# A change to a kernel

A Trainium2 kernel in raw Bass. Each change is traced through the code before it is run; then its result is given, and at the end why.

## The inputs

From the reference program:

~~~python
D_MODEL = 1024
BATCH = 1
SEQ = 512
DEPTH = 1
GRID_W = 64
CTX_LEN = 256
FF_HALF = 2816
F_GROUPS = 4
F_GROUP_DIM = 128
F_WIDTH = F_GROUPS * F_GROUP_DIM
M_HEADS = 4
M_HEAD_DIM = 256
M_WIDTH = M_HEADS * M_HEAD_DIM
CONV_K = 3
CHUNK = 128
N_ADA = 9
EPS = 1e-6
COL_F = 0
COL_Q = COL_F + F_WIDTH
COL_K = COL_Q + M_WIDTH
COL_V = COL_K + M_WIDTH
COL_O = COL_V + M_WIDTH
COL_GATES = COL_O + M_WIDTH
COL_BR = COL_GATES + 4 * M_HEADS
IN_WIDTH = COL_BR + 2 * D_MODEL
DN_HEADS = 8
DN_HEAD_DIM = 128
DN_DIM = DN_HEADS * DN_HEAD_DIM
DN_CHUNK = 64
CONV_WIDTH = 4
SGU_GROUPS = 8
SGU_GROUP_DIM = 128
SGU_DIM = SGU_GROUPS * SGU_GROUP_DIM
SGU_CHUNK = 128
N_GROUPS = 4
EXPERTS_PER_GROUP = 4
N_EXPERTS = N_GROUPS * EXPERTS_PER_GROUP
TOP_K_IN_GROUP = 2
EXPERT_FF = 256
DEEPNORM_ALPHA = (2.0 * DEPTH) ** 0.25
DEEPNORM_BETA = (8.0 * DEPTH) ** -0.25
LN_EPS = 1e-5
NORM_EPS = 1e-6
PROJ_SIZES = (3 * DN_DIM, DN_DIM, DN_HEADS, DN_HEADS, 2 * SGU_DIM, D_MODEL, D_MODEL)
def setup_inputs(seed=0):
    out = dict(first_inputs(seed))
    for name, value in second_inputs(seed + 1).items():
        if name != "x":
            out[name + "_2"] = value
    return out
def setup_inputs(seed=0):
    import zlib
    import numpy as np
    out = dict(_drawn_inputs(seed))
    spreads = {}
    factors = {'conv_b': 36.957,
     'head_g': 2.782,
     'sgu_ln_g_2': 5.486,
     'sgu_ln_b_2': 30.532,
     'router_group_b_2': 6.702,
     'router_expert_b_2': 29.398,
     'ln2_b_2': 2.851,
     'dn_norm_g_2': 2.803,
     'spatial_b_2': 2.76}
    for name, (base, spread) in spreads.items():
        noise = np.random.default_rng([zlib.crc32(name.encode()), seed]).standard_normal(out[name].shape)
        drawn = base * np.exp(spread * noise) if base else spread * noise
        out[name] = __import__('jax').numpy.asarray(drawn.astype(out[name].dtype))
    for name, factor in factors.items():
        out[name] = (out[name] * factor).astype(out[name].dtype)
    return out
~~~

## The kernel

This version passes the check below. Parts that the changes do not touch are left out, as marked.

~~~python
import numpy as np
import concourse.bass as bass
from concourse import mybir
F32 = mybir.dt.float32
F32R = mybir.dt.float32r
ALU = mybir.AluOpType
ACT = mybir.ActivationFunctionType
ds = bass.ds
P = 128
D = 1024
KT = D // P
T = 512
TC = 256
# ... lines 14 to 17 left out
MH = 4
DH = 256
NCH = T // P
NCC = TC // P
DNH = 8
NE = 16
# ... lines 24 to 26 left out
NBLK = 7
NSTAT = 4
EPG = NE // 4
NSTEP = NBLK * EPG
REC = D + 8
RING_RAW, RING_W = 6, 6
# ... lines 33 to 39 left out
TMP = CONST + 4608
MAIN = TMP + 5 * W * 4 + 1024
# ... lines 42 to 46 left out
PARAM_AT = {}
# ... lines 48 to 58 left out
START = {}
# ... lines 60 to 69 left out
    def sem(self, name):
        s = self.nc.alloc_semaphore(f"{self.name}_{name}")
        self.used.append(s)
        return s
# ... lines 74 to 86 left out
        lo, hi = max(a, at), min(b, at + n)
# ... lines 88 to 103 left out
    sp, e.loaded_upto = (e.loaded_upto, min(upto + 2, NSLOTS)), max(e.loaded_upto, min(upto + 2, NSLOTS))
# ... lines 105 to 135 left out
def pe_feature_major(e, p, kt, ntile, xh, xl, ctx, between=None, ready=None):
    done = None
# ... lines 138 to 145 left out
        done = three_pass(e, e.bank[2 * p + n][:, :], e.whi[p][:, at:at + P], e.wlo[p][:, at:at + P],
                          xh[:, k, 0:T], xl[:, k, 0:T], k == 0, k == kt - 1)
    if ctx:
        for n in range(ntile):
            for k in range(kt):
                at = (n * kt + k) * P
                done = three_pass(e, e.bank[4 + p][:, n * TC:(n + 1) * TC], e.whi[p][:, at:at + P],
                                  e.wlo[p][:, at:at + P], xh[:, k, T:W], xl[:, k, T:W], k == 0, k == kt - 1)
    return done
def pe_token_major(e, p, ncol, xh, xl, ctx):
    done = None
    for t in range(NCH + (NCC if ctx else 0)):
        bank = e.bank[2 * p + t // 2] if t < NCH else e.bank[4 + p]
        out = bank[:, (t % 2) * ncol:(t % 2 + 1) * ncol]
        for k in range(KT):
            col = slice(k * ncol, (k + 1) * ncol)
            tok = slice(t * P, (t + 1) * P)
            e.nc.tensor.matmul(out, xh[:, k, tok], e.whi[p][:, col], start=k == 0, stop=False)
            e.nc.tensor.matmul(out, xh[:, k, tok], e.wlo[p][:, col], start=False, stop=False)
            done = e.nc.tensor.matmul(out, xl[:, k, tok], e.whi[p][:, col], start=False, stop=k == KT - 1)
# ... lines 166 to 174 left out
        self.e, self.st = e, Stage(e, "cond")
# ... lines 176 to 180 left out
        self.used, self.parted, self.turned, self.mixed, self.chain = (
            self.st.sem(n) for n in ("used", "parted", "turned", "mixed", "chain"))
# ... lines 183 to 201 left out
        e, V = self.e, self.e.nc.vector
# ... lines 203 to 249 left out
def prologue(e):
    st = Stage(e, "ada")
# ... lines 252 to 257 left out
    params_in, x_in, used, parted, turned, silu, ones_set, consts_set, chain = (
        st.sem(n) for n in ("params_in", "x_in", "used", "parted", "turned", "silu", "ones_set", "consts_set", "chain"))
# ... lines 260 to 323 left out
        st.sem(n) for n in ("squared", "summed", "mean_ready", "std_ready", "rstd_ready"))
# ... lines 325 to 376 left out
        self.e, self.st, self.w, self.y, self.uh, self.ul = e, Stage(e, name), w, y, uh, ul
        self.acc, self.post, self.pre, self.store = acc, post, pre, store
# ... lines 379 to 481 left out
def ffn(e, name, up, down, w, htiles, uh, ul, y, hid_at, front=None, late_load=None, cond=None):
    st = Stage(e, name)
# ... lines 484 to 493 left out
    with nc.Block() as block:
# ... lines 495 to 515 left out
        def _(pe):
            if front is not None:
                front.pe(pe)
            for half in range(2):
# ... lines 520 to 537 left out
                d0, d1 = START[f"{down}{half}"]
# ... lines 539 to 673 left out
        for st in r.stages:
            st.close()
def project_1(e, uh, ul, K, Q, V, XF, bias_tok, front, rows):
    st = Stage(e, "proj")
# ... lines 678 to 688 left out
    with nc.Block() as block:
# ... lines 690 to 702 left out
        def _(pe):
# ... lines 704 to 718 left out
            x0, x1 = START["wxf"]
# ... lines 720 to 756 left out
        def _(dve):
            front.dve(dve)
            def conv(w, conv_at, m0):
                def body(nm, i, p, g, ih, gh):
                    dve.wait_ge(e.acc_free, g + 1)
                    for n in range(2):
# ... lines 763 to 771 left out
                        for c, _ in parts_of(w):
                            lo, hi = c.start, c.stop
# ... lines 774 to 777 left out
                        for c, _ in parts_of(w):
                            lo, hi = c.start, c.stop
# ... lines 780 to 802 left out
            x0, x1 = START["wxf"]
# ... lines 804 to 818 left out
class ScanRows:
    def __init__(self, e, GR, LF, B, RM, ZERO, MP, GC, AE):
        self.e, self.st = e, Stage(e, "rows")
# ... lines 822 to 837 left out
    def link(self, dve, ins):
        self.linked += 1
        ins.then_inc(self.chain, 1)
        dve.wait_ge(self.chain, self.linked)
    def dve_gates(self, dve):
        nc, R, link = self.e.nc, 36, self.link
# ... lines 844 to 847 left out
        nc, R, link = self.e.nc, 36, self.link
# ... lines 849 to 861 left out
        nc, link, walk = self.e.nc, self.link, self.walk
# ... lines 863 to 874 left out
    def dve_rows(self, dve):
        B, RM = self.B, self.RM
        self.e.nc.vector.scalar_tensor_tensor(B[:, :], B[:, :], -1.0, RM[:, :], ALU.mult, ALU.subtract
                                              ).then_inc(self.rows_ready, 1)
# ... lines 879 to 881 left out
        for m, (rows, bank, at) in enumerate(((self.LF, 6, 0), (self.B, 6, n * R), (self.GR, 7, 0))):
# ... lines 883 to 894 left out
def scan(e, Q, K, V, C, S, HT, RM, LF, GC, AE, DEC, SEL, MASK, tnum_at):
    st = Stage(e, "scan")
# ... lines 897 to 907 left out
    W1, WM = (st.sb(n, [P, MH, P], TMP + m * 2048) for m, n in enumerate(("w1", "wm")))
# ... lines 909 to 912 left out
    sel_in, zeroed, dec_psum, dec_ready, turned, kept, bc_done, w1_done, wm_done, sw_done, kw_done, num_done, inter_done, aged, upd_done,         c_done, t_done, rd_done, h_first, h_scaled, h_again, chain = (
# ... lines 914 to 927 left out
    with nc.Block() as block:
# ... lines 929 to 934 left out
        def _(pe):
            def turn(n):
                kind, c, m = turns[n]
# ... lines 938 to 1003 left out
        def _(act):
            def keep(n):
                kind, c, m = turns[n]
# ... lines 1007 to 1082 left out
        def _(dve):
            done = [0]
            def link(ins):
                done[0] += 1
                ins.then_inc(chain, 1)
                dve.wait_ge(chain, done[0])
# ... lines 1089 to 1153 left out
class TurnGate:
    def __init__(self, e, name, x, heads, rstd, gain, gate, oh, ol, factor=None):
        self.e, self.st, self.heads, self.wide, self.factor = e, Stage(e, name), heads, D // heads, factor
# ... lines 1157 to 1161 left out
        self.chain, self.ms_ready, self.sd_ready, self.scaled, self.turned, self.v_ready, self.hi_ready, self.lo_ready = (
            self.st.sem(n) for n in ("chain", "ms_ready", "sd_ready", "scaled", "turned", "v_ready", "hi_ready",
                                     "lo_ready"))
    def dve_norm(self, dve):
        nc, done = self.e.nc, [0]
        def link(ins):
            done[0] += 1
            ins.then_inc(self.chain, 1)
            dve.wait_ge(self.chain, done[0])
# ... lines 1171 to 1180 left out
        ins = nc.vector.tensor_tensor(self.ms[:, :], self.ms[:, :], self.mv[:, :, 1], ALU.add)
        if f is not None:
            link(ins)
            link(nc.vector.tensor_tensor(self.ms[:, :], self.ms[:, :], f, ALU.mult))
            ins = nc.vector.tensor_tensor(self.ms[:, :], self.ms[:, :], f, ALU.mult)
# ... lines 1186 to 1228 left out
    st = Stage(e, "four")
# ... lines 1230 to 1235 left out
        st.sem(n) for n in ("const_in", "ab_psum", "ab_ready", "y_psum", "y_ready", "hi_ready", "lo_ready", "u_in"))
# ... lines 1237 to 1319 left out
    st = Stage(e, seg + "_s")
# ... lines 1321 to 1355 left out
    st = Stage(e, seg)
# ... lines 1357 to 1385 left out
class DeltaRows:
    def __init__(self, e, GR, R, SEL, COL, GL, at):
        self.e, self.st, self.GR, self.R, self.SEL, self.COL, self.GL = e, Stage(e, "drows"), GR, R, SEL, COL, GL
# ... lines 1389 to 1398 left out
    def act_rows(self, act):
        nc, e, R, x, t1, t2, H = self.e.nc, self.e, self.R, self.x, self.t1, self.t2, DNH
        db, al = PARAM_AT["dt_bias"], PARAM_AT["a_log"]
# ... lines 1402 to 1417 left out
    def dve_rows(self, dve):
        nc, R, x, t1, zero = self.e.nc, self.R, self.x, self.t1, self.zero
        done = [0]
        def link(ins):
            done[0] += 1
            ins.then_inc(self.chain, 1)
            dve.wait_ge(self.chain, done[0])
        dve.wait_ge(self.sel_in, 16)
        link(nc.vector.memset(zero[:, :], 0.0))
        dve.wait_ge(self.ln_ready, 1)
        link(nc.vector.scalar_tensor_tensor(x[:, :], x[:, :], 0.0, t1[:, :], ALU.max, ALU.add))
        link(nc.vector.tensor_scalar(x[:, :], x[:, :], self.ea[:, 0:1], -1.0, ALU.mult, ALU.mult))
        for c in range(NCH):
            cc = slice(c * P, (c + 1) * P)
            last = nc.vector.tensor_tensor_scan(R[:, 0, cc], zero[:, cc], x[:, cc], 0.0, ALU.add, ALU.add)
        last.then_inc(self.g_ready, 1)
        dve.wait_ge(self.g_ready, 1)
        for c in range(NCH):
            cc = slice(c * P, (c + 1) * P)
            last = nc.vector.tensor_scalar(x[:, cc], R[:, 0, cc], R[:, 0, (c + 1) * P - 1:(c + 1) * P], -1.0,
                                           ALU.subtract, ALU.mult)
        last.then_inc(self.kd_pre, 1)
# ... lines 1440 to 1460 left out
def project_2(e, xh, xl, QF, KF, KT_, VT, GR, RQ, CN, CK, front, rows, at):
    st = Stage(e, "proj2")
# ... lines 1463 to 1467 left out
    con_done, tap_done, silu_done, spilled, turned, kept, squared, r2_done, rr_done, chain = (
        st.sem(n) for n in ("con_done", "tap_done", "silu_done", "spilled", "turned", "kept", "squared", "r2_done",
                            "rr_done", "chain"))
# ... lines 1471 to 1480 left out
    with nc.Block() as block:
# ... lines 1482 to 1570 left out
        def _(dve):
            front.dve(dve)
            done = [0]
            def link(ins):
                done[0] += 1
                ins.then_inc(chain, 1)
                dve.wait_ge(chain, done[0])
# ... lines 1578 to 1618 left out
def delta(e, QF, KF, KT_, VT, R, SEL, COL, CN, CK, GL, LMASK, DMASK, area):
    st = Stage(e, "delta")
# ... lines 1621 to 1629 left out
    N, X, XT = ([halves(f"{n}{r}") for r in range(2)] for n in ("n", "x", "xt"))
# ... lines 1631 to 1633 left out
    EA, EB = half("ea"), half("eb")
# ... lines 1635 to 1656 left out
    with nc.Block() as block:
# ... lines 1658 to 1663 left out
        def _(pe):
# ... lines 1665 to 1685 left out
            def first_turn(c, x):
                wait(pe, "x1", 2 * c + x + 1)
# ... lines 1688 to 1787 left out
        def _(act):
            def decay(c, x):
                wait(act, "dec", 2 * c + x + 1)
                nc.scalar.activation(EA[:, :], EA[:, :], ACT.Exp)
                nc.scalar.activation(EB[:, :], EB[:, :], ACT.Exp, scale=-1.0).then_inc(s["dec_exp"], 1)
# ... lines 1793 to 1801 left out
            def turn(c, m, x):
                wait(act, "t_psum", tstep(c, m, x) + 1)
                wait(act, "xy_psum", step(c, m, x) + 1)
                nc.scalar.activation(X[c % 2][x][:, :], e.bank[x][:, :], ACT.Copy).then_inc(s["x_ready"], 1)
# ... lines 1806 to 1849 left out
        def _(pool):
# ... lines 1851 to 1858 left out
            def lowest(c, x):
# ... lines 1860 to 1862 left out
                nc.gpsimd.tensor_tensor(four(X[c % 2][x]), four(N[c % 2][x]), mask(0), ALU.mult).then_inc(s["l0"], 1)
# ... lines 1864 to 1890 left out
        def _(dve):
# ... lines 1892 to 1914 left out
            def unit(c, x):
                wait(dve, "l0", 2 * c + x + 1)
                nc.vector.scalar_tensor_tensor(four(X[c % 2][x]), four(X[c % 2][x]), -1.0,
                                               e.ident[:, :].unsqueeze(1).to_broadcast([P, 4, P]),
                                               ALU.mult, ALU.add).then_inc(s["x1"], 1)
# ... lines 1920 to 1964 left out
def sgu_project(e, xh, xl, VT, LNP, UG):
    st = Stage(e, "sguv")
# ... lines 1967 to 1969 left out
    rs = st.sb("rs", [P, NCH], TMP + 320)
    nrm = [st.sb(f"nrm{r}", [P, D], TMP + 1024 + r * D * 4) for r in range(2)]
    ln_in, gelu_done, var_ready, std_ready, chain = (st.sem(n) for n in ("ln_in", "gelu_done", "var_ready", "std_ready",
# ... lines 1973 to 1976 left out
    with nc.Block() as block:
# ... lines 1978 to 1996 left out
        def _(act):
# ... lines 1998 to 2006 left out
            nc.scalar.activation(rs[:, :], mv[:, :, 1], ACT.Sqrt, bias=e.eps[:, 1:2]).then_inc(std_ready, 1)
# ... lines 2008 to 2014 left out
        def _(dve):
            done = [0]
            def link(ins):
                done[0] += 1
                ins.then_inc(chain, 1)
                dve.wait_ge(chain, done[0])
# ... lines 2021 to 2037 left out
class Spatial:
    def __init__(self, e, VT, UG, WS, SB, gh, gl):
        self.e, self.st = e, Stage(e, "spat")
# ... lines 2041 to 2045 left out
        self.ws_in, self.w_ready, self.mixed, self.t_ready, self.v_ready, self.hi_ready, self.lo_ready = (
            self.st.sem(n) for n in ("ws_in", "w_ready", "mixed", "t_ready", "v_ready", "hi_ready", "lo_ready"))
# ... lines 2048 to 2093 left out
class OutRows:
    def __init__(self, e, yh, yl, X, XR, LN1, at):
        self.e, self.st, self.yh, self.yl, self.ready = e, Stage(e, "late"), yh, yl, None
        self.X, self.XR, self.LN1 = X, XR, LN1
        self.a, self.b = START["w_out2"]
        sb = self.st.sb
        self.hi, self.lo = (sb(n, [P, 2, T], TMP + 8192 + m * 4096, F32R) for m, n in enumerate(("xth", "xtl")))
# ... lines 2101 to 2104 left out
        self.sd, self.rs = sb("sd", [P, NCH], at + 5920), sb("rs", [P, NCH], at + 5952)
        self.MC = sb("mc", [P, NCH, 32], at + 5984)
        self.res_in, self.rw_in, self.ln_in, self.res_turned, self.res_rows, self.rwh_ready, self.rwl_ready, \
            self.gw_ready, self.const_psum, self.turned, self.hi_ready, self.lo_ready, self.routed, self.mv_ready, \
            self.sd_ready, self.chain, self.half_row, self.row_ready = (self.st.sem(n) for n in (
# ... lines 2110 to 2120 left out
    def sp_second(self, sp):
        self.ready(sp, KT - 1)
        sp.dma_start(self.LN1[:, :], self.e.dram["ln1_rows"]).then_inc(self.ln_in, 16)
# ... lines 2124 to 2144 left out
    def pe(self, pe):
        nc, e = self.e.nc, self.e
        def product(p, t, k):
            out = e.bank[2 * p + t // 2][:, (t % 2) * 256:(t % 2 + 1) * 256]
            col, tok = slice(k * 256, (k + 1) * 256), slice(t * P, (t + 1) * P)
# ... lines 2150 to 2163 left out
        def route(i):
# ... lines 2165 to 2167 left out
            for t in range(NCH):
                out, tok = e.bank[6][:, (NCH * i + t) * 32:(NCH * i + t + 1) * 32], slice(t * P, (t + 1) * P)
# ... lines 2170 to 2221 left out
    def dve_slots(self, dve):
# ... lines 2223 to 2232 left out
        for i in range(self.b - self.a):
# ... lines 2234 to 2238 left out
            for t in range(NCH):
                last = nc.vector.tensor_tensor(self.X[:, t, cols], self.X[:, t, cols],
# ... lines 2241 to 2243 left out
            for t in range(NCH):
                last = nc.vector.bn_stats(self.stats[:, t, i, :], self.X[:, t, cols])
# ... lines 2246 to 2250 left out
    def link(self, dve, ins):
        self.linked += 1
        ins.then_inc(self.chain, 1)
        dve.wait_ge(self.chain, self.linked)
    def dve_low(self, dve, i):
        if i:
            dve.wait_ge(self.routed, i)
        for n in range(2):
            dve.wait_ge(self.hi_ready, 2 * i + n + 1)
# ... lines 2260 to 2266 stand in the diff
        each = lambda x: x.unsqueeze(2).to_broadcast([P, NCH, 32])
        dve.wait_ge(self.const_psum, 1)
        link(nc.vector.tensor_copy(self.CC[:, 0, :], e.bank[7][:, 0:32]))
        link(nc.vector.tensor_tensor(self.CC[:, 1, :], e.bank[7][:, 32:64], self.RB[:, :], ALU.add))
        dve.wait_ge(self.mv_ready, 1)
# ... lines 2272 to 2293 stand in the diff
        self.tok, self.dest, self.gsel = tok, dest, gsel
        off = [TMP + 4096]
        def small(n, *dims):
            t = self.st.sb(n, [P] + list(dims), off[0])
            off[0] += (int(np.prod(dims)) * 4 + 31) // 32 * 32
            return t
        self.PRI, self.BASE0 = small("pri", 4), small("base0", 4)
        self.LG, self.EX, self.M1, self.EQ, self.MG, self.IN, self.TM, self.MA, self.MB, self.M2, self.ED, self.SM, \
            self.GP, self.W1, self.W2, self.CI = (small(n, NCH, c) for n, c in (
# ... lines 2303 to 2317 stand in the diff
        sp.dma_start(self.BASE0[:, :], d["group_base"]).then_inc(self.const_in, 16)
        sp.dma_start(self.TRI[:, :], d["before"]).then_inc(self.const_in, 16)
        sp.dma_start(self.tok[:, :, D:REC], d["rec_tail"]).then_inc(self.const_in, 16)
    def pe_count(self, pe):
        nc, e = self.e.nc, self.e
# ... lines 2323 to 2329 stand in the diff
        act.wait_ge(self.e1_pre, 1)
        nc.scalar.activation(self.EX[:, :, :], self.TM[:, :, :], ACT.Exp).then_inc(self.e1_ready, 1)
    def act_second(self, act):
        act.wait_ge(self.e2_pre, 1)
        self.e.nc.scalar.activation(self.ED[:, :, :], self.SM[:, :, :], ACT.Exp).then_inc(self.e2_ready, 1)
    def pool(self, pool, xs, scattered):
        nc = self.e.nc
        pool.wait_ge(self.dest_ready, 1)
        pool.wait_ge(self.rec_ready, 1)
        for t in range(NCH):
            pool.wait_ge(self.late.row_ready, t + 1)
            nc.gpsimd.indirect_dma_start(out=xs, out_offset=bass.IndirectOffsetOnAxis(ap=self.dest[:, t:t + 1], axis=0),
                                         in_=self.tok[:, t, :], in_offset=None).then_inc(scattered, 16)
    def dve(self, dve):
        e, nc = self.e, self.e.nc
        done = [0]
        V = nc.vector
        AX = mybir.AxisListType.X
        def link(ins):
            done[0] += 1
            ins.then_inc(self.chain, 1)
            dve.wait_ge(self.chain, done[0])
        def wide(x, n=4):
            return x.to_broadcast([P, NCH, n])
        def every(x):
            return x[:, 0, :].unsqueeze(1).to_broadcast([P, NCH, 4])
        EQ, MG, MA, MB, M1, M2, IN, TM, GP, EX, ED, SM, W1, W2, CI, LG = (
            self.EQ, self.MG, self.MA, self.MB, self.M1, self.M2, self.IN, self.TM, self.GP, self.EX, self.ED, self.SM,
            self.W1, self.W2, self.CI, self.LG)
        pri = self.PRI[:, :].unsqueeze(1).to_broadcast([P, NCH, 4])
        def first_max(out, logits, top, last_sem=None):
            link(V.tensor_tensor(EQ[:, :, :], logits, wide(top[:, :, :]), ALU.is_equal))
            link(V.tensor_tensor(EQ[:, :, :], EQ[:, :, :], pri, ALU.mult))
            link(V.tensor_reduce(M2[:, :, :], EQ[:, :, :], AX, ALU.max))
            if last_sem is None:
                link(V.tensor_tensor(out[:, :, :], EQ[:, :, :], wide(M2[:, :, :]), ALU.is_equal))
            else:
# ... lines 2367 to 2434 stand in the diff
    I32, U32 = mybir.dt.int32, mybir.dt.uint32
    tok = st.sb("tok", [P, NCH, REC], MAIN + 81920)
    XB = [st.sb(f"xb{r}", [P, REC], MAIN + 98432 + r * REC * 4) for r in range(2)]
    raw = [st.sb(f"raw{r}", [P, 2048], MAIN + 32768 + r * 8192) for r in range(RING_RAW)]
    w_at = [BASE, BASE + 16384, BASE + 32768, MAIN, MAIN + 114944, MAIN + 81920]
    wh = [st.sb(f"wh{r}", [P, 2048], w_at[r], F32R) for r in range(RING_W)]
    wl = [st.sb(f"wl{r}", [P, 2048], w_at[r] + 8192, F32R) for r in range(RING_W)]
# ... lines 2442 to 2447 left out
    dest = st.sb("dest", [P, NCH], MAIN + 139520, U32)
    gsel = st.sb("gsel", [P, 3], MAIN + 139552, I32)
# ... lines 2450 to 2452 left out
    rs = [st.sb(f"rs{r}", [P, 1], MAIN + 139840 + r * 32) for r in range(2)]
    sd = [st.sb(f"sd{r}", [P, 1], MAIN + 139904 + r * 32) for r in range(2)]
    route = Grouping(e, late, tok, dest, gsel)
    landed = [st.sem(f"landed{r}") for r in range(RING_RAW)]
    xb_in = [st.sem(f"xb_in{r}") for r in range(2)]
    out_done = [st.sem(f"out_done{r}") for r in range(2)]
    init_done, scattered, lnp_in, hi_done, lo_done, pe_slot, silu_done, gate_done, pe_turn, hh_done, hl_done, \
        x_turn, xh_done, xs_ready, evac_done, stat_done, mv_done, sd_done, rs_done, rows_done, gain_done, y_done = (
            st.sem(n) for n in ("init_done", "scattered", "lnp_in", "hi_done", "lo_done", "pe_slot",
# ... lines 2462 to 2465 left out
    for x in range(NSTEP):
        order += [("A", x), ("B", x)] + ([("D", x - 1)] if x else [])
    order.append(("D", NSTEP - 1))
    slot = {key: s for s, key in enumerate(order)}
    def lo_ready(eng, s):
        eng.wait_ge(lo_done, s + 1)
    sp_span, pool_span = feed_ahead(e, late.b)
    with nc.Block() as block:
        @block.sync
        def _(sp):
            products_sp(e, sp, lead, (sp_span[0], late.a + 1))
            late.sp_first(sp)
            feed_sp(e, sp, (late.a + 1, sp_span[1]))
            late.sp_second(sp)
            route.sp(sp)
            sp.dma_start(e.dram["xs"], e.dram["moe_init"]).then_inc(init_done, 16)
            group = [None] * 3
            for s, (kind, x) in enumerate(order):
                b, j = x // EPG, 3 * (x % EPG) + "ABD".index(kind)
                if s == RING_RAW:
                    sp.wait_ge(scattered, 16 * NCH)
                    sp.dma_start(XB[0][:, :], e.dram["xs"][0:P, :]).then_inc(xb_in[0], 16)
                if s == RING_RAW + 2:
                    sp.dma_start(XB[1][:, :], e.dram["xs"][P:2 * P, :]).then_inc(xb_in[1], 16)
                if kind == "A" and x % EPG == 0 and b >= 2:
                    sp.wait_ge(evac_done, b - 1)
                    sp.wait_ge(rows_done, b - 1)
                    sp.dma_start(XB[b % 2][:, :], e.dram["xs"][b * P:(b + 1) * P, :]).then_inc(xb_in[b % 2], 16)
                if s >= RING_RAW:
                    lo_ready(sp, s - RING_RAW)
                elif s == 4:
                    sp.wait_ge(late.res_rows, 2 * NCH)
                if s == 12:
                    sp.dma_start(LNP[:, :], e.dram["ln2_rows"]).then_inc(lnp_in, 16)
                if b < NSTAT:
# ... lines 2501 to 2507 stand in the diff
            for r in range(2):
                sp.wait_ge(out_done[r], 16 * ((NBLK + 1 - r) // 2))
        @block.gpsimd
        def _(pool):
            feed_pool(e, pool, pool_span)
            def deliver(b):
                r = b % 2
                pool.wait_ge(y_done, b + 1)
                pool.wait_ge(rows_done, b + 1)
                nc.gpsimd.indirect_dma_start(out=e.dram["out"], out_offset=bass.IndirectOffsetOnAxis(
                    ap=rows[r][:, :], axis=0), in_=Y[r][:, :], in_offset=None).then_inc(out_done[r], 16)
            pool.wait_ge(init_done, 16)
            route.pool(pool, e.dram["xs"], scattered)
            for b in range(NBLK):
                deliver(b)
        @block.tensor
        def _(pe):
            products_pe(e, pe, lead)
            late.pe(pe)
            route.pe_count(pe)
            def turn_block(b):
                pe.wait_ge(xb_in[b % 2], 16 * (b // 2) + 16)
# ... lines 2530 to 2559 left out
            def down(x):
# ... lines 2561 to 2563 left out
                if j == 0 and b:
                    pe.wait_ge(evac_done, b)
# ... lines 2566 to 2588 left out
        def _(act):
            products_act(e, act, lead)
            late.act(act)
            def hi(s):
                act.wait_ge(landed[s % RING_RAW], 16 * (s // RING_RAW) + 16)
                if s >= RING_W:
                    act.wait_ge(pe_slot, s - RING_W + 1)
                nc.scalar.activation(wh[s % RING_W][:, :], raw[s % RING_RAW][:, :], ACT.Copy).then_inc(hi_done, 1)
            def x_hi(b):
                act.wait_ge(x_turn, b + 1)
                if b >= 2:
                    act.wait_ge(pe_slot, slot["B", EPG * (b - 1) - 1] + 1)
                for n in range(2):
                    last = nc.scalar.activation(xsh[b % 2][:, 4 * n:4 * n + 4, :],
                                                e.bank[6 + n][:, :].rearrange("p (k t) -> p k t", t=P), ACT.Copy)
                last.then_inc(xh_done, 1)
            def silu(x):
                act.wait_ge(pe_slot, slot["B", x] + 1)
# ... lines 2607 to 2609 left out
            def hidden(x):
                act.wait_ge(pe_turn, x + 1)
                if x >= 2:
                    act.wait_ge(pe_slot, slot["D", x - 2] + 1)
# ... lines 2614 to 2618 left out
            route.act_logits(act)
            act.wait_ge(e.slot_done, late.b)
            for s in range(4):
                hi(s)
                if s == 1:
                    route.act_second(act)
            act.wait_ge(late.row_ready, NCH)
            hi(4)
            x_hi(0)
            act.wait_ge(scattered, 16 * NCH)
            hi(5)
            for x in range(NSTEP + 1):
                if x:
                    hidden(x - 1)
                if 0 < x < NSTEP - 2:
                    hi(slot["A", x + 2])
                if x < NSTEP:
                    silu(x)
                if x + 2 < NSTEP:
                    hi(slot["B", x + 2])
                if x % EPG == 1 and x > EPG:
                    root(x // EPG - 1)
                if x % EPG == EPG - 1 and x // EPG + 1 < NBLK:
                    x_hi(x // EPG + 1)
                if x + 1 < NSTEP:
                    hi(slot["D", x + 1])
            root(NBLK - 1)
        @block.vector
        def _(dve):
            products_dve(e, dve, lead)
            late.dve_slots(dve)
            route.dve(dve)
            def lo(s):
                dve.wait_ge(hi_done, s + 1)
                nc.vector.tensor_tensor(wl[s % RING_W][:, :], raw[s % RING_RAW][:, :], wh[s % RING_W][:, :].bitcast(F32),
                                        ALU.subtract).then_inc(lo_done, 1)
            def x_lo(b):
                dve.wait_ge(xh_done, b + 1)
                for n in range(2):
                    last = nc.vector.tensor_tensor(xsl[b % 2][:, 4 * n:4 * n + 4, :],
                                                   e.bank[6 + n][:, :].rearrange("p (k t) -> p k t", t=P),
                                                   xsh[b % 2][:, 4 * n:4 * n + 4, :].bitcast(F32), ALU.subtract)
                last.then_inc(xs_ready, 1)
            def gate(x):
                b, j = x // EPG, x % EPG
                dve.wait_ge(silu_done, x + 1)
                dve.wait_ge(xb_in[b % 2], 16 * (b // 2) + 16)
                if x >= 2:
                    dve.wait_ge(pe_turn, x - 1)
                nc.vector.scalar_tensor_tensor(h[x % 2][:, :], sil[x % 2][:, :], XB[b % 2][:, D + j:D + j + 1],
                                               e.bank[x % 2][:, EFF:2 * EFF], ALU.mult, ALU.mult).then_inc(gate_done, 1)
            def hidden_lo(x):
                dve.wait_ge(hh_done, x + 1)
                nc.vector.tensor_tensor(hl[x % 2][:, :], e.bank[2 + x % 2][:, 0:EFF], hh[x % 2][:, :].bitcast(F32),
                                        ALU.subtract).then_inc(hl_done, 1)
            def evacuate(b):
                r = b % 2
                dve.wait_ge(pe_slot, slot["D", EPG * b + EPG - 1] + 1)
                if b >= 2:
                    dve.wait_ge(out_done[r], 16 * (b // 2))
                for n in range(2):
                    c = slice(n * 512, (n + 1) * 512)
                    last = nc.vector.scalar_tensor_tensor(Y[r][:, c], XB[r][:, c], ALPHA, e.bank[4 + n][:, :],
                                                          ALU.mult, ALU.add)
                last.then_inc(evac_done, 1)
                nc.vector.tensor_copy(rows[r][:, :], XB[r][:, D + 4:D + 5]).then_inc(rows_done, 1)
            def normalise(b):
                r = b % 2
                dve.wait_ge(evac_done, b + 1)
# ... lines 2688 to 2692 left out
            def centre(b):
                r = b % 2
                dve.wait_ge(sd_done, b + 1)
                nc.vector.reciprocal(rs[r][:, :], sd[r][:, :]).then_inc(rs_done, 1)
                dve.wait_ge(rs_done, b + 1)
                dve.wait_ge(mv_done, b + 1)
                if b == 0:
                    dve.wait_ge(lnp_in, 16)
                nc.vector.scalar_tensor_tensor(Y[r][:, :], Y[r][:, :], mv[r][:, 0:1], LNP[:, 0:D], ALU.subtract, ALU.mult
                                               ).then_inc(gain_done, 1)
# ... lines 2703 to 2713 stand in the diff
                if 0 < x < NSTEP - 2:
                    lo(slot["A", x + 2])
                if x < NSTEP:
                    gate(x)
                if x % EPG == 0 and x:
                    evacuate(x // EPG - 1)
                if x + 2 < NSTEP:
                    lo(slot["B", x + 2])
                if x % EPG == EPG - 1 and x // EPG + 1 < NBLK:
                    x_lo(x // EPG + 1)
                if x + 1 < NSTEP:
                    lo(slot["D", x + 1])
                if x % EPG == 0 and x:
                    normalise(x // EPG - 1)
                if x % EPG == 1 and x > EPG:
                    centre(x // EPG - 1)
            centre(NBLK - 1)
    for r in lead:
        for stage in r.stages:
            stage.close()
    late.st.close()
    route.st.close()
    st.close()
def layout_stream(w, kt, ntile, order=None):
    k, n = w.shape
# ... lines 2739 to 2758 left out
def layout_inputs(i):
    g = {n: np.asarray(v) for n, v in i.items()}
    dram = {}
# ... lines 2762 to 2765 left out
    xf, q, k, v, o, gt, gf, gm = np.split(w_in, np.cumsum([512, 1024, 1024, 1024, 1024, 16, 1024]), axis=1)
# ... lines 2767 to 2804 left out
        dram[n] = layout_stream(m, KT, 2)
# ... lines 2806 to 2847 left out
    tok, ch = np.kron(dft(T // 64), dft(64)), dft(P)
# ... lines 2849 to 2855 left out
    e.nc, e.dram, e.cleared = nc, dram, []
# ... lines 2857 to 2869 left out
    e.ident, e.ones, e.mean_ones = (resident(n, [P, P]) for n in ("ident", "ones", "mean_ones"))
    e.one_col, e.eps = resident("one_col", [P, 1]), resident("eps", [P, 2])
    e.bank = [nc.alloc_psum_tensor(f"bank{b}", [P, 512], F32) for b in range(8)]
# ... lines 2873 to 2876 left out
def program(nc, dram):
# ... lines 2878 to 2889 left out
    K, V, Q = at("K", [P, KT, W], 74752), at("V", [P, NCH + NCC, D + MH], 99328), at("Q", [P, KT, T], 124032)
# ... lines 2891 to 2941 left out
    back_in = [back.sem(f"in{k}") for k in range(4)]
# ... lines 2943 to 2966 left out
    X, XR, LN1 = at("X2", [P, NCH, D], 114944), at("XR2", [P, KT, T], 65536), at("LN1", [P, 2 * D], 106688)
    late = OutRows(e, yh, yl, X, XR, LN1, MAIN + 131328)
    mixed, late.ready = product_gate_split(e, "w_sgu", gh, gl, GS, GD, yh, yl,
                                           ready=lambda pe, k: pe.wait_ge(space.lo_ready, k + 1),
                                           pe_last=late.pe_first, act_last=late.act_first)
# ... lines 2972 to 2978 left out
    dram = {n[:-5]: nc.dram_tensor(n, a.shape, F32, kind="ExternalInput").ap() for n, a in arrays.items()}
    for n, shape in INTERNAL:
        dram[n] = nc.dram_tensor(f"{n}_scratch", shape, F32, kind="Internal").ap()
# ... lines 2982 to 2985 left out
~~~

## The check

Each version is built for the chip and then run in the instruction-level simulator with its race detector on. The run must end, and the outputs must be finite and agree with the reference within bounds. A version can fail by a data race, a semaphore race, a deadlock, NaN or inf, wrong values, a read of memory that it has not written, or a refusal by the build. The simulator fills memory that was never written with NaN and refuses most reads of bytes that still belong to an earlier tile. The race detector takes semaphore waits and drains, with what follows from them, as order. Queue order serves between TensorE's matmuls and transposes, except in the row-tile case below; on another engine it does not order a compute instruction's write after an earlier compute instruction's read, whatever the distance. It also counts as data races, when nothing orders them, two engines on one PSUM bank and 32-partition quadrant, reads included; two matmuls from different row tiles of one tiling mode into one bank and quadrant; and two Pool instructions in which different Q7 cores both read or both write the same 16 partitions, the cores being counted from each operand's start partition. A wait on an engine's compute instruction covers its earlier compute instructions. Most reads of SBUF or PSUM bytes last written under another tensor's name are refused, padding included.

## Change 1, to the kernel above

~~~diff
--- before.py
+++ after.py
@@ -2260,7 +2260,7 @@
             self.e.nc.vector.scalar_tensor_tensor(self.lo[:, n, :], self.e.bank[4 + n][:, :], self.gain(i, n),
                                                   self.hi[:, n, :].bitcast(F32), ALU.mult, ALU.subtract
                                                   ).then_inc(self.lo_ready, 1)
-    def dve_logits(self, dve, LG):
+    def dve_logits(self, dve, LG, tok):
         nc, e = self.e.nc, self.e
         link = lambda ins: self.link(dve, ins)
         wide = lambda m: self.CC[:, m:m + 1, :].to_broadcast([P, NCH, 32])
@@ -2272,22 +2272,24 @@
         link(nc.vector.tensor_tensor(self.MC[:, :, :], wide(0), each(self.mv[:, :, 0]), ALU.mult))
         dve.wait_ge(self.sd_ready, 1)
         link(nc.vector.reciprocal(self.rs[:, :], self.sd[:, :]))
+        self.dve_rows_first(dve, tok, (0, 1, 2))
         dve.wait_ge(self.routed, 4)
         link(nc.vector.tensor_reduce(LG[:, :, :], e.bank[6][:, :].rearrange("p (i t c) -> p t c i", i=4, c=32),
                                      mybir.AxisListType.X, ALU.add))
         link(nc.vector.tensor_tensor(LG[:, :, :], LG[:, :, :], self.MC[:, :, :], ALU.subtract))
         link(nc.vector.tensor_tensor(LG[:, :, :], LG[:, :, :], each(self.rs[:, :]), ALU.mult))
         link(nc.vector.tensor_tensor(LG[:, :, :], LG[:, :, :], wide(1), ALU.add))
-    def dve_rows(self, dve, tok, ts):
+    def dve_rows_first(self, dve, tok, ts):
         nc = self.e.nc
         dve.wait_ge(self.ln_in, 16)
         for t in ts:
             nc.vector.scalar_tensor_tensor(tok[:, t, 0:D], self.X[:, t, :], self.mv[:, t, 0:1], self.LN1[:, 0:D],
                                            ALU.subtract, ALU.mult).then_inc(self.half_row, 1)
-        for t in ts:
+    def dve_rows_second(self, dve, tok):
+        for t in range(NCH):
             dve.wait_ge(self.half_row, t + 1)
-            nc.vector.scalar_tensor_tensor(tok[:, t, 0:D], tok[:, t, 0:D], self.rs[:, t:t + 1], self.LN1[:, D:2 * D],
-                                           ALU.mult, ALU.add).then_inc(self.row_ready, 1)
+            self.e.nc.vector.scalar_tensor_tensor(tok[:, t, 0:D], tok[:, t, 0:D], self.rs[:, t:t + 1],
+                                                  self.LN1[:, D:2 * D], ALU.mult, ALU.add).then_inc(self.row_ready, 1)
 class Grouping:
     def __init__(self, e, late, tok, dest, gsel):
         self.e, self.st, self.late = e, Stage(e, "route"), late
@@ -2303,15 +2305,17 @@
                 ("lg", 32), ("ex", 4), ("m1", 1), ("eq", 4), ("mg", 4), ("in", 4), ("tm", 4), ("ma", 4), ("mb", 4),
                 ("m2", 1), ("ed", 1), ("sm", 1), ("gp", 1), ("w1", 1), ("w2", 1), ("ci", 4)))
         self.TRI = self.st.sb("tri", [P, P], MAIN + 140032)
-        self.CNT, self.PRE, self.PM, self.NT = (small(n, NCH, 4) for n in ("cnt", "pre", "pm", "nt"))
-        self.RK, self.D0, self.D1, self.LT, self.DF = (small(n, NCH, 1) for n in ("rk", "d0", "d1", "lt", "df"))
-        self.X1, self.X2, self.EE, self.EB, self.B1 = (small(n, 1, 4) for n in ("x1", "x2", "ee", "eb", "b1"))
+        self.PM, self.GT, self.IG = small("pm", NCH, 4), small("gt", NCH, 4), small("ig", NCH, 4 * EPG)
+        self.D1 = small("d1", NCH, 1)
+        self.NT, self.X1, self.X2, self.EE, self.EB, self.C0, self.DB = (
+            small(n, 1, 4) for n in ("nt", "x1", "x2", "ee", "eb", "c0", "db"))
         self.LE, self.GB = small("le", 3, 3), small("gb", 3, 1)
         assert off[0] <= TMP + 8192
         self.const_in, self.e1_pre, self.e1_ready, self.e2_pre, self.e2_ready, self.mg_ready, self.count_psum, \
-            self.dest_ready, self.rec_ready, self.chain = (
+            self.dest_ready, self.rec_ready, self.gsel_ready, self.chain = (
                 self.st.sem(n) for n in ("const_in", "e1_pre", "e1_ready", "e2_pre", "e2_ready", "mg_ready", "count_psum",
-                                         "dest_ready", "rec_ready", "chain"))
+                                         "dest_ready", "rec_ready", "gsel_ready", "chain"))
+        self.late_chain = self.st.sem("late_chain")
     def sp(self, sp):
         d = self.e.dram
         sp.dma_start(self.PRI[:, :], d["priority"]).then_inc(self.const_in, 16)
@@ -2323,7 +2327,11 @@
         pe.wait_ge(self.mg_ready, 1)
         pe.wait_ge(self.const_in, 64)
         mg = self.MG[:, :, :].rearrange("p t g -> p (t g)")
-        nc.tensor.matmul(e.bank[4][:, 0:16], self.TRI[:, :], mg, start=True, stop=True)
+        nc.tensor.matmul(e.bank[4][:, 0:16], self.TRI[:, :], mg, start=True, stop=False)
+        for t in range(NCH - 1):
+            nc.tensor.matmul(e.bank[4][:, 4 * t + 4:16], e.ones[:, :],
+                             self.MG[:, t, :].unsqueeze(1).to_broadcast([P, NCH - 1 - t, 4]),
+                             start=False, stop=t == NCH - 2)
         nc.tensor.matmul(e.bank[5][:, 0:16], e.ones[:, :], mg, start=True, stop=True).then_inc(self.count_psum, 1)
     def act_logits(self, act):
         nc = self.e.nc
@@ -2367,68 +2375,63 @@
                 V.tensor_tensor(out[:, :, :], EQ[:, :, :], wide(M2[:, :, :]), ALU.is_equal).then_inc(last_sem, 1)
                 dve.wait_ge(last_sem, 1)
         dve.wait_ge(self.const_in, 64)
-        self.late.dve_logits(dve, LG)
+        V.tensor_scalar(self.C0[:, 0, :], self.BASE0[:, :], -1.0, 384.0, ALU.mult, ALU.add)
+        V.memset(self.EB[:, :, :], 0.0)
+        self.late.dve_logits(dve, LG, self.tok)
         lg = LG[:, :, 0:4]
         link(V.tensor_reduce(M1[:, :, :], lg, AX, ALU.max))
         V.tensor_tensor(TM[:, :, :], lg, wide(M1[:, :, :]), ALU.subtract).then_inc(self.e1_pre, 1)
         first_max(MG, lg, M1, self.mg_ready)
-        self.late.dve_rows(dve, self.tok, (0, 1))
-        dve.wait_ge(self.e1_ready, 1)
-        link(V.tensor_reduce(GP[:, :, :], EX[:, :, :], AX, ALU.add))
-        for n in range(4):
-            sub = LG[:, :, 4 + EPG * n:4 + EPG * (n + 1)]
-            link(V.tensor_tensor(TM[:, :, :] if n else IN[:, :, :], sub, wide(MG[:, :, n:n + 1]), ALU.mult))
-            if n:
-                link(V.tensor_tensor(IN[:, :, :], IN[:, :, :], TM[:, :, :], ALU.add))
+        ig = self.IG[:, :, :].rearrange("p t (g x) -> p t g x", g=4)
+        link(V.tensor_tensor(ig, LG[:, :, 4:4 + 4 * EPG].rearrange("p t (g x) -> p t g x", g=4),
+                             MG[:, :, :].unsqueeze(3).to_broadcast([P, NCH, 4, EPG]), ALU.mult))
+        link(V.tensor_reduce(IN[:, :, :], self.IG[:, :, :].rearrange("p t (g x) -> p t x g", g=4), AX, ALU.add))
         link(V.tensor_reduce(M1[:, :, :], IN[:, :, :], AX, ALU.max))
         first_max(MA, IN[:, :, :], M1)
         link(V.scalar_tensor_tensor(IN[:, :, :], MA[:, :, :], -BIG, IN[:, :, :], ALU.mult, ALU.add))
         link(V.tensor_reduce(W2[:, :, :], IN[:, :, :], AX, ALU.max))
+        V.tensor_tensor(SM[:, :, :], W2[:, :, :], M1[:, :, :], ALU.subtract).then_inc(self.e2_pre, 1)
         first_max(MB, IN[:, :, :], W2)
-        V.tensor_tensor(SM[:, :, :], W2[:, :, :], M1[:, :, :], ALU.subtract).then_inc(self.e2_pre, 1)
-        self.late.dve_rows(dve, self.tok, (2, 3))
+        self.late.dve_rows_first(dve, self.tok, (3,))
         dve.wait_ge(self.count_psum, 1)
         rank = e.bank[4][:, 0:16].rearrange("p (t g) -> p t g", g=4)
-        link(V.tensor_copy(self.CNT[:, :, :], e.bank[5][:, 0:16].rearrange("p (t g) -> p t g", g=4)))
-        V.memset(self.PRE[:, 0, :], 0.0)
-        link(V.tensor_copy(self.PRE[:, 1, :], self.CNT[:, 0, :]))
-        for t in range(2, NCH):
-            link(V.tensor_tensor(self.PRE[:, t, :], self.PRE[:, t - 1, :], self.CNT[:, t - 1, :], ALU.add))
-        V.tensor_tensor(self.NT[:, 0, :], self.PRE[:, NCH - 1, :], self.CNT[:, NCH - 1, :], ALU.add)
-        link(V.tensor_tensor(self.PM[:, :, :], rank, self.PRE[:, :, :], ALU.add))
+        counts = e.bank[5][:, 0:16].rearrange("p (t g) -> p g t", g=4)
+        link(V.tensor_reduce(self.NT[:, 0, :], counts, AX, ALU.add))
+        link(V.tensor_scalar(self.X1[:, :, :], self.NT[:, :, :], 128.5, None, ALU.is_gt))
+        link(V.scalar_tensor_tensor(self.X2[:, :, :], self.NT[:, :, :], 256.5, self.X1[:, :, :], ALU.is_gt, ALU.add))
+        link(V.scalar_tensor_tensor(self.X1[:, :, :], self.NT[:, :, :], 384.5, self.X2[:, :, :], ALU.is_gt, ALU.add))
+        link(V.tensor_copy(self.EB[:, 0, 1:4], self.X1[:, 0, 0:3]))
+        link(V.tensor_tensor(self.EE[:, 0, 2:4], self.EB[:, 0, 2:4], self.X1[:, 0, 0:2], ALU.add))
+        V.tensor_copy(self.EB[:, 0, 2:3], self.EE[:, 0, 2:3])
+        link(V.tensor_tensor(self.EB[:, 0, 3:4], self.EE[:, 0, 3:4], self.X1[:, 0, 0:1], ALU.add))
+        link(V.scalar_tensor_tensor(self.DB[:, :, :], self.EB[:, :, :], 128.0, self.C0[:, :, :], ALU.mult, ALU.add))
+        V.tensor_tensor(self.PM[:, :, :], rank, self.BASE0[:, :].unsqueeze(1).to_broadcast([P, NCH, 4]), ALU.add)
+        link(V.scalar_tensor_tensor(self.GT[:, :, :], rank, 127.5, every(self.DB), ALU.is_gt, ALU.mult))
+        link(V.tensor_tensor(self.PM[:, :, :], self.PM[:, :, :], self.GT[:, :, :], ALU.add))
         link(V.tensor_tensor(self.PM[:, :, :], self.PM[:, :, :], MG[:, :, :], ALU.mult))
-        V.tensor_reduce(self.RK[:, :, :], self.PM[:, :, :], AX, ALU.add)
-        link(V.tensor_scalar(self.X1[:, :, :], self.NT[:, 0:1, :], 128.5, None, ALU.is_gt))
-        link(V.scalar_tensor_tensor(self.X2[:, :, :], self.NT[:, 0:1, :], 256.5, self.X1[:, :, :], ALU.is_gt, ALU.add))
-        link(V.scalar_tensor_tensor(self.X1[:, :, :], self.NT[:, 0:1, :], 384.5, self.X2[:, :, :], ALU.is_gt, ALU.add))
-        link(V.tensor_copy(self.EE[:, 0, 0:1], self.X1[:, 0, 0:1]))
-        for g in range(1, 4):
-            link(V.tensor_tensor(self.EE[:, 0, g:g + 1], self.EE[:, 0, g - 1:g], self.X1[:, 0, g:g + 1], ALU.add))
-        link(V.tensor_tensor(self.EB[:, :, :], self.EE[:, :, :], self.X1[:, :, :], ALU.subtract))
+        link(V.tensor_reduce(self.D1[:, :, :], self.PM[:, :, :], AX, ALU.add))
+        V.tensor_copy(self.dest[:, :], self.D1[:, :, 0]).then_inc(self.dest_ready, 1)
+        dve.wait_ge(self.e1_ready, 1)
+        link(V.tensor_reduce(GP[:, :, :], EX[:, :, :], AX, ALU.add))
+        dve.wait_ge(self.e2_ready, 1)
+        link(V.scalar_tensor_tensor(W1[:, :, :], ED[:, :, :], 1.0, GP[:, :, :], ALU.add, ALU.mult))
+        link(V.reciprocal(W1[:, :, :], W1[:, :, :]))
+        link(V.tensor_tensor(TM[:, :, :], MB[:, :, :], wide(ED[:, :, :]), ALU.mult))
+        link(V.tensor_tensor(CI[:, :, :], MA[:, :, :], TM[:, :, :], ALU.add))
+        V.tensor_tensor(self.tok[:, :, D:D + 4], CI[:, :, :], wide(W1[:, :, :]), ALU.mult).then_inc(self.rec_ready, 1)
+        self.late.dve_rows_second(dve, self.tok)
+    def dve_groups(self, dve):
+        V, done = self.e.nc.vector, [0]
+        def link(ins):
+            done[0] += 1
+            ins.then_inc(self.late_chain, 1)
+            dve.wait_ge(self.late_chain, done[0])
+        link(V.tensor_tensor(self.EE[:, :, :], self.EB[:, :, :], self.X1[:, :, :], ALU.add))
         for b in range(3):
             last = V.tensor_scalar(self.LE[:, b, :], self.EE[:, 0, 0:3], b + 0.5, None, ALU.is_lt)
         link(last)
-        link(V.tensor_reduce(self.GB[:, :, :], self.LE[:, :, :], AX, ALU.add))
-        V.tensor_copy(self.gsel[:, :], self.GB[:, :, 0])
-        link(V.tensor_scalar(self.B1[:, :, :], self.EB[:, :, :], 128.0, 384.0, ALU.mult, ALU.add))
-        link(V.tensor_tensor(self.PM[:, :, :], MG[:, :, :], every(self.B1), ALU.mult))
-        link(V.tensor_reduce(self.D1[:, :, :], self.PM[:, :, :], AX, ALU.add))
-        link(V.tensor_tensor(self.PM[:, :, :], MG[:, :, :], self.BASE0[:, :].unsqueeze(1).to_broadcast([P, NCH, 4]),
-                             ALU.mult))
-        link(V.tensor_reduce(self.D0[:, :, :], self.PM[:, :, :], AX, ALU.add))
-        V.tensor_scalar(self.LT[:, :, :], self.RK[:, :, :], 127.5, None, ALU.is_lt)
-        link(V.tensor_tensor(self.DF[:, :, :], self.D0[:, :, :], self.D1[:, :, :], ALU.subtract))
-        link(V.tensor_tensor(self.DF[:, :, :], self.DF[:, :, :], self.LT[:, :, :], ALU.mult))
-        link(V.tensor_tensor(self.D1[:, :, :], self.D1[:, :, :], self.RK[:, :, :], ALU.add))
-        link(V.tensor_tensor(self.D1[:, :, :], self.D1[:, :, :], self.DF[:, :, :], ALU.add))
-        V.tensor_copy(self.dest[:, :], self.D1[:, :, 0]).then_inc(self.dest_ready, 1)
-        dve.wait_ge(self.e2_ready, 1)
-        link(V.scalar_tensor_tensor(W1[:, :, :], ED[:, :, :], 1.0, GP[:, :, :], ALU.add, ALU.mult))
-        link(V.reciprocal(W1[:, :, :], W1[:, :, :]))
-        link(V.tensor_tensor(W2[:, :, :], W1[:, :, :], ED[:, :, :], ALU.mult))
-        link(V.tensor_tensor(CI[:, :, :], MA[:, :, :], wide(W1[:, :, :]), ALU.mult))
-        link(V.tensor_tensor(TM[:, :, :], MB[:, :, :], wide(W2[:, :, :]), ALU.mult))
-        V.tensor_tensor(self.tok[:, :, D:D + 4], CI[:, :, :], TM[:, :, :], ALU.add).then_inc(self.rec_ready, 1)
+        link(V.tensor_reduce(self.GB[:, :, :], self.LE[:, :, :], mybir.AxisListType.X, ALU.add))
+        V.tensor_copy(self.gsel[:, :], self.GB[:, :, 0]).then_inc(self.gsel_ready, 1)
 def moe(e, lead, late):
     nc = e.nc
     st = Stage(e, "moe")
@@ -2501,7 +2504,7 @@
                     src = e.dram["moe_w"][b * 3 * EPG + j]
                 else:
                     if group[b - NSTAT] is None:
-                        sp.wait_ge(route.dest_ready, 1)
+                        sp.wait_ge(route.gsel_ready, 1)
                         group[b - NSTAT] = sp.value_load(gsel[0:1, b - NSTAT:b - NSTAT + 1], min_val=0, max_val=3)
                     src = e.dram["moe_w"][ds(group[b - NSTAT] * (3 * EPG) + j, 1)].rearrange("a p n -> p (a n)")
                 sp.dma_start(raw[s % RING_RAW][:, :], src).then_inc(landed[s % RING_RAW], 16)
@@ -2703,11 +2706,13 @@
                 dve.wait_ge(gain_done, b + 1)
                 nc.vector.scalar_tensor_tensor(Y[r][:, :], Y[r][:, :], rs[r][:, :], LNP[:, D:2 * D], ALU.mult, ALU.add
                                                ).then_inc(y_done, 1)
-            for n in range(4):
+            dve.wait_ge(scattered, 16 * (NCH - 1))
+            for n in range(3):
                 lo(n)
             x_lo(0)
-            for n in range(4, RING_W):
+            for n in range(3, RING_W):
                 lo(n)
+            route.dve_groups(dve)
             for x in range(NSTEP + 1):
                 if x:
                     hidden_lo(x - 1)
~~~

### Trace

1. Hunks in order.
- `dve_logits` gains `tok` and calls `dve_rows_first(dve, tok, (0, 1, 2))` before `routed` 4.
- `dve_rows` splits in two over `half_row` and `row_ready`.
- `Grouping` drops CNT, PRE, RK, D0, LT, DF and B1, adds GT, IG, C0 and DB, and adds semaphores `gsel_ready` and `late_chain`.
- `pe_count` accumulates three more matmuls into bank 4.
- The `dve` body is rewritten, and `dve_groups` is moved out of it.
- SP waits on `gsel_ready` instead of `dest_ready`.
- The DVE startup gains `dve.wait_ge(scattered, 16 * (NCH - 1))`, and `lo(3)` moves behind `x_lo(0)`.

2. Row halves. `mv` is covered by `mv_ready`, LN1 by `ln_in` 16, and `rs` by its link. `half_row` receives three increments, then one for t=3. The second pass waits 1, 2, 3, 4 before reading `tok[:, t, 0:D]`. All increments come from DVE in order, so each count names one row. `row_ready` ends at 4, as ACT and Pool need.

3. Is tok written too early? It spans MAIN+81920 to 98432. LN1 starts at 106688, X2 at 114944, and XR2 ends at 81920. No printed tile read by the remaining routing matmuls overlaps tok. `const_in` 64 already covers the DMA into its tail. The places of yh and yl are left out, but `dve_slots` has consumed the w_out2 products before `mv` exists.

4. Space from TMP+4096: PRI and BASE0 take 64 bytes and the old statistics tiles 1248. PM 64, GT 64, IG 256, D1 32, seven small tiles 224, LE 64 and GB 32 add 736. The total is 2048, well below the 4096 asserted.

5. Bank 4. The first matmul starts columns 0:16 with `stop=False`. Then t=0 adds into 4:16, t=1 into 8:16 and t=2 into 12:16, using moving shapes [3,4], [2,4] and [1,4]. Tile t thus receives the counts of all earlier tiles, which replaces PRE. Only the first has `start=True`, so the written bits persist on those columns, and the Trainium skill's PSUM page states that such matmuls then add. The 2-D output has the same element count as the 3-D moving operand. Whether the builder compares the shapes is not printed; a zero step is an ordinary element step. `count_psum` is on the last matmul, and matmuls complete in program order.

6. Expert selection. `ig` multiplies LG[4:20] by MG broadcast over x. After merging, each operand needs at most three free dimensions. The reduction views IG as (t, x, g) with steps 16, 1, 4 and gives [P, 4, 4]. TM remains ACT's input here, and its later overwrite follows `e1_ready`. SM is issued after W2 is linked, and `first_max(MB...)` leaves M1 and W2 alone. These hold.

7. Group arithmetic. X1 holds the overflow block counts a, b, c, d. EB becomes 0, a; EE[2:4] is a+b, b+c; then EB2=a+b and EB3=b+c+a. That is the old exclusive sum. The unlinked copy to EB2 touches no byte of the next instruction, which reads EE3 and X1[0] and writes EB3; its link covers the copy. The early unlinked memset and C0 are covered by many later links.

8. Destination. DB = 128*EB + 384 - BASE0. For rank below 127.5 the result is rank+BASE0; above, it is rank+128*EB+384. That matches the removed formula. GT has only `rank` in PSUM. The unlinked PM write is covered by GT's link. Weights: `tok[:, :, D:D+4]`=(MA+MB*ED)*W1 with W1=1/((1+ED)*GP), the same value regrouped. The removed `e1_ready` wait reappears before GP, and `e2_ready` before W1.

9. `dve_groups`: EE, LE, GB and gsel are chained on `late_chain` with a fresh counter. SP first needs gsel at b=4, s=48 or later, and waits `gsel_ready`. EB and X1 now have to survive x_hi(0), x_lo(0) and possibly silu(0). The places of xsh, xsl and sil are left out, so aliasing with TMP+4096..6144 cannot be settled.

10. Could the new startup wait hang? Scatters need `init_done`, `dest_ready`, `rec_ready` and `row_ready`, all produced before DVE reaches it. ACT performs `act_second` after hi(1), which needs no lo. SP loads XB[0] after `scattered` 64, PE turns it, ACT does x_hi(0), and DVE reaches x_lo(0) having done lo(0..2). The full turn order is left out, but block 0's turn needs no lo(3) on the printed lines. No cycle appears.

11. Can the count 48 be met by different increments? Pool's loop issues four indirect DMAs, each with `.then_inc(scattered, 16)`, waiting only on `row_ready` t+1 between them, never on an earlier scatter. By the time DVE reaches the wait, `row_ready` 4 is already due, so all four may be in flight. Scatter 3 can add its increments before scatter 0, 1 or 2 finishes. The Trainium skill's DMA page says that sharing one semaphore among DMAs in flight lets a partial threshold pass early, and that DMAs on one queue are not ordered by completion. Other waits on `scattered` use 64, the full total, which is unambiguous. This one is at 48 of 64.

12. Does that ambiguity also corrupt data? lo(0..2) write wl0 to wl2 at BASE, outside tok. lo(5), over tok's bytes at MAIN+90112, waits `hi_done` 6, which ACT gives only after `scattered` 64. The early passage harms no visible byte, yet the wait itself remains satisfiable by different increments.

13. Ranking: arithmetic, row ordering and space hold. The operand shape in step 5 and the hidden aliases in step 9 are only possible faults. The ambiguous wait at 48 stands on printed lines whatever the timing. The forecast is a semaphore race on `scattered`, with the remaining doubt being whether the detector treats the Pool queue's DMA increments as ordered.

Verdict before the run: it fails with a semaphore race (chance of passing: 32 in 100).

### Result

The version failed with a semaphore race.

~~~text
SemaphoreRace: DVE (I-20014) waits for semaphore $220 moe_scattered >= 48, which can be met by Pool (I-16747) (incremented it to 16), Pool (I-16751) (incremented it to 32), Pool (I-16755) (incremented it to 48) and also by Pool (I-16751) (incremented it to 32), Pool (I-16755) (incremented it to 48), Pool (I-16759) (incremented it to 64): on hardware the wait may pass after either.
~~~

## Trying a fix

Step 11 found this. The DVE wait I-20014 at 48 on `scattered` counts Pool's I-16747, I-16751 and I-16755, but I-16759 can supply 16 instead of I-16747. The wait needs all four scatters, `16 * NCH`; other printed `scattered` waits already use it.

~~~diff
--- before.py
+++ after.py
@@ -2707,5 +2707,5 @@
                 nc.vector.scalar_tensor_tensor(Y[r][:, :], Y[r][:, :], rs[r][:, :], LNP[:, D:2 * D], ALU.mult, ALU.add
                                                ).then_inc(y_done, 1)
-            dve.wait_ge(scattered, 16 * (NCH - 1))
+            dve.wait_ge(scattered, 16 * NCH)
             for n in range(3):
                 lo(n)
~~~

At 64 every scatter's increment is needed, so no other set meets the wait. No cycle should arise: the fourth scatter needs `row_ready` 4, `rec_ready`, `dest_ready` and `init_done`, and none of them depends on `lo(0)`. The total is still 64. The remaining risk is a fault hidden so far, such as `EB` or `X1` sharing bytes with a tile in a left-out line before `dve_groups`, or the three added matmuls. That risk is moderate. Chance of passing: 84 in 100.

The patched version passed the check.

The run confirms that a threshold of 64 closes the semaphore race and that no fault hidden behind it shows in the simulator; the patched version was not run on a chip. The patch cures the ambiguity. It gives up letting `lo(0)` to `lo(2)` start on DVE before the fourth scatter's completion. It does not prove the wait itself needed, and the other hunks passed only together.

## Why change 1 failed

The rule that decides the case comes from the message: a wait must not be satisfiable by different sets of increments. Program order on Pool is no completion order for its DMAs, so the full total is the count that names all four scatters. Before the change no printed DVE line waited on `scattered`, and the SP and ACT waits already stood at the full total.

On a chip the wait could really pass early, yet no printed access depends on it. `lo(0)` to `lo(2)` write weight tiles based at `BASE`. `x_lo(0)` and `lo(5)` are held behind 64 through SP and ACT. So likely only the checker objects here; the value of `BASE` is left out, and this is not run.

The trace in hindsight. Step 11 decided it. Two side statements are false. Step 9's "s=48 or later" is off by one: `order` holds 2 entries for x=0 and 3 for each x from 1 to 15, so A of x=16 is s=47. Step 10's "all produced before DVE reaches it" fails for `init_done`, which comes from an SP DMA that DVE does not wait for; no printed line closes a cycle through it, and the patched version ran to the end. Steps 3 and 9 left placements open, and step 12's "outside tok" rests on the left-out `BASE`. The patched version keeps the three added bank 4 matmuls and the place of `dve_groups`, and it passed, so step 5's shape doubt and step 9's alias doubt brought no failure in the check.

To carry over. When a wait is added on a semaphore that several DMAs in flight share, check each increment that the threshold does not count. It must be ordered after the wait, or after the increments that the wait counts. If it is ordered after neither, a different subset can meet the count, even when one queue issues them all.
